# Reassignment of the PSUM banks that hold the second block's FOX value projection, between the differential and FOX attention passes

A Trainium2 kernel in raw Bass, reviewed for correctness before it was run.

## The reference

~~~python
import jax, jax.numpy as jnp
from jax import lax
import numpy as np
import math
D_MODEL = 1024
BATCH = 1
SEQ = 512
DEPTH = 1
PLE_DIM = 256
MLA_HEADS = 4
QK_NOPE_DIM = 128
QK_ROPE_DIM = 64
QK_HEAD_DIM = QK_NOPE_DIM + QK_ROPE_DIM
V_HEAD_DIM = 128
Q_LORA_RANK = 256
KV_LORA_RANK = 128
ROPE_THETA = 10000.0
MLA_WIDTH = MLA_HEADS * V_HEAD_DIM
Q_BLOCK = 128
MLSTM_HEADS = 4
MLSTM_HEAD_DIM = 128
MLSTM_WIDTH = MLSTM_HEADS * MLSTM_HEAD_DIM
CONV_WIDTH = 4
CHUNK = 64
D_MIX = MLA_WIDTH + MLSTM_WIDTH
IN_SIZES = (Q_LORA_RANK, KV_LORA_RANK, QK_ROPE_DIM, MLSTM_WIDTH, MLSTM_WIDTH, MLSTM_WIDTH, MLSTM_WIDTH, MLSTM_HEADS, MLSTM_HEADS)
D_IN = sum(IN_SIZES)
D_FF = ((8 * D_MODEL + 3 * 256 - 1) // (3 * 256)) * 256
EPS = 1e-6
def rms_norm(x, g):
    xf = x.astype(jnp.float32)
    y = xf * lax.rsqrt(jnp.mean(xf * xf, axis=-1, keepdims=True) + EPS)
    return (y * g.astype(jnp.float32)).astype(x.dtype)
def split_cols(z, sizes):
    offs = np.cumsum(sizes)[:-1].tolist()
    return jnp.split(z, offs, axis=-1)
def rope_cos_sin(positions):
    inv_freq = ROPE_THETA ** (-jnp.arange(0, QK_ROPE_DIM, 2, dtype=jnp.float32) / QK_ROPE_DIM)
    ang = positions.astype(jnp.float32)[..., None] * inv_freq
    return jnp.cos(ang), jnp.sin(ang)
def apply_rope(t, cos, sin):
    tf = t.astype(jnp.float32)
    t1, t2 = tf[..., :QK_ROPE_DIM // 2], tf[..., QK_ROPE_DIM // 2:]
    return jnp.concatenate([t1 * cos - t2 * sin, t2 * cos + t1 * sin], axis=-1).astype(t.dtype)
def causal_mla(q, k, v):
    B, S, H, _ = q.shape
    nb = S // Q_BLOCK
    qb = (q * (QK_HEAD_DIM ** -0.5)).reshape(B, nb, Q_BLOCK, H, QK_HEAD_DIM).transpose(1, 0, 3, 2, 4)
    key_pos = jnp.arange(S)
    def one_block(args):
        q_blk, blk = args
        s = jnp.einsum('bhqd,bkhd->bhqk', q_blk, k).astype(jnp.float32)
        q_pos = blk * Q_BLOCK + jnp.arange(Q_BLOCK)
        s = jnp.where(key_pos[None, :] <= q_pos[:, None], s, -jnp.inf)
        pr = jax.nn.softmax(s, axis=-1).astype(v.dtype)
        return jnp.einsum('bhqk,bkhv->bqhv', pr, v)
    out = lax.map(one_block, (qb, jnp.arange(nb)))
    return out.transpose(1, 0, 2, 3, 4).reshape(B, S, H * V_HEAD_DIM)
def causal_dwconv(t, w, b):
    S = t.shape[1]
    tp = jnp.pad(t, ((0, 0), (CONV_WIDTH - 1, 0), (0, 0)))
    acc = b
    for j in range(CONV_WIDTH):
        acc = acc + w[j] * tp[:, j:j + S]
    return acc
def mlstm_chunkwise(q, k, v, i_pre, f_pre):
    out_dtype = q.dtype
    B, S, NH, DH = q.shape
    nc = S // CHUNK
    f32 = jnp.float32
    def chunks4(t):
        return t.astype(f32).reshape(B, nc, CHUNK, NH, DH).transpose(1, 0, 3, 2, 4)
    def chunks3(t):
        return t.astype(f32).reshape(B, nc, CHUNK, NH).transpose(1, 0, 3, 2)
    qc_all = chunks4(q)
    kc_all = chunks4(k) * (DH ** -0.5)
    vc_all = chunks4(v)
    ic_all = chunks3(i_pre)
    fc_all = jax.nn.log_sigmoid(chunks3(f_pre))
    tril = jnp.tril(jnp.ones((CHUNK, CHUNK), dtype=bool))
    def step(carry, xs):
        C, n, m = carry
        qc, kc, vc, ic, fc = xs
        b = jnp.cumsum(fc, axis=-1)
        g = b[..., -1]
        d = b[..., :, None] - b[..., None, :] + ic[..., None, :]
        d = jnp.where(tril, d, -jnp.inf)
        m_inter = b + m[..., None]
        m_j = jnp.maximum(m_inter, d.max(axis=-1))
        s = jnp.einsum('bhld,bhsd->bhls', qc, kc) * jnp.exp(d - m_j[..., None])
        inter = jnp.exp(m_inter - m_j)
        num = jnp.einsum('bhls,bhsv->bhlv', s, vc) + inter[..., None] * jnp.einsum('bhld,bhdv->bhlv', qc, C)
        den = s.sum(axis=-1) + inter * jnp.einsum('bhld,bhd->bhl', qc, n)
        h = num / jnp.maximum(jnp.abs(den), jnp.exp(-m_j))[..., None]
        a = g[..., None] - b + ic
        m_new = jnp.maximum(g + m, a.max(axis=-1))
        decay = jnp.exp(g + m - m_new)
        w = jnp.exp(a - m_new[..., None])
        C_new = decay[..., None, None] * C + jnp.einsum('bhs,bhsd,bhsv->bhdv', w, kc, vc)
        n_new = decay[..., None] * n + jnp.einsum('bhs,bhsd->bhd', w, kc)
        return (C_new, n_new, m_new), h
    init = (jnp.zeros((B, NH, DH, DH), f32), jnp.zeros((B, NH, DH), f32), jnp.zeros((B, NH), f32))
    _, h = lax.scan(step, init, (qc_all, kc_all, vc_all, ic_all, fc_all))
    return h.transpose(1, 0, 3, 2, 4).reshape(B, S, NH, DH).astype(out_dtype)
def first_inputs(seed: int = 0) -> dict:
    key = jax.random.key(seed)
    ks = jax.random.split(key, 26)
    f32 = jnp.float32
    def nrm(k, shape, scale):
        return jax.random.normal(k, shape, f32) * scale
    def gain(k, shape):
        return 1.0 + 0.05 * jax.random.normal(k, shape, f32)
    L = DEPTH
    x = nrm(ks[0], (BATCH, SEQ, D_MODEL), 1.0)
    p = nrm(ks[1], (DEPTH, BATCH, SEQ, PLE_DIM), 1.0)
    offset = jax.random.randint(ks[2], (BATCH, 1), 0, 1024, dtype=jnp.int32)
    positions = (offset + jnp.arange(SEQ, dtype=jnp.int32)[None, :]).astype(jnp.int32)
    return {
        "x": x,
        "p": p,
        "positions": positions,
        "attn_pre_norm": gain(ks[3], (L, D_MODEL)),
        "attn_post_norm": gain(ks[4], (L, D_MODEL)),
        "w_in": nrm(ks[5], (L, D_MODEL, D_IN), D_MODEL ** -0.5),
        "q_norm": gain(ks[6], (L, Q_LORA_RANK)),
        "kv_norm": gain(ks[7], (L, KV_LORA_RANK)),
        "w_uq": nrm(ks[8], (L, Q_LORA_RANK, MLA_HEADS * QK_HEAD_DIM), Q_LORA_RANK ** -0.5),
        "w_ukv": nrm(ks[9], (L, KV_LORA_RANK, MLA_HEADS * (QK_NOPE_DIM + V_HEAD_DIM)), KV_LORA_RANK ** -0.5),
        "conv_w": nrm(ks[10], (L, CONV_WIDTH, 2 * MLSTM_WIDTH), CONV_WIDTH ** -0.5),
        "conv_b": nrm(ks[11], (L, 2 * MLSTM_WIDTH), 0.02),
        "gate_bias_i": nrm(ks[12], (L, MLSTM_HEADS), 0.1),
        "gate_bias_f": 3.0 + nrm(ks[13], (L, MLSTM_HEADS), 0.5),
        "mlstm_norm": gain(ks[14], (L, MLSTM_WIDTH)),
        "w_out": nrm(ks[15], (L, D_MIX, D_MODEL), D_MIX ** -0.5),
        "ffn_pre_norm": gain(ks[16], (L, D_MODEL)),
        "ffn_post_norm": gain(ks[17], (L, D_MODEL)),
        "w_gate": nrm(ks[18], (L, D_MODEL, D_FF), D_MODEL ** -0.5),
        "w_up": nrm(ks[19], (L, D_MODEL, D_FF), D_MODEL ** -0.5),
        "w_down": nrm(ks[20], (L, D_FF, D_MODEL), D_FF ** -0.5),
        "w_ple_proj": nrm(ks[21], (L, PLE_DIM, D_MODEL), PLE_DIM ** -0.5),
        "w_ple_gate": nrm(ks[22], (L, D_MODEL, D_MODEL), D_MODEL ** -0.5),
    }
def first_block(x, p, positions, attn_pre_norm, attn_post_norm, w_in, q_norm, kv_norm, w_uq, w_ukv,
              conv_w, conv_b, gate_bias_i, gate_bias_f, mlstm_norm, w_out, ffn_pre_norm, ffn_post_norm,
              w_gate, w_up, w_down, w_ple_proj, w_ple_gate):
    B, S, _ = x.shape
    cos, sin = rope_cos_sin(positions)
    hd = (B, S, MLSTM_HEADS, MLSTM_HEAD_DIM)
    h = x
    for i in range(DEPTH):
        u = rms_norm(h, attn_pre_norm[i])
        c_q, c_kv, k_rope, m_q, m_k, m_v, m_o, m_i, m_f = split_cols(u @ w_in[i], IN_SIZES)
        q = (rms_norm(c_q, q_norm[i]) @ w_uq[i]).reshape(B, S, MLA_HEADS, QK_HEAD_DIM)
        kv = (rms_norm(c_kv, kv_norm[i]) @ w_ukv[i]).reshape(B, S, MLA_HEADS, QK_NOPE_DIM + V_HEAD_DIM)
        q_nope, q_pe = q[..., :QK_NOPE_DIM], q[..., QK_NOPE_DIM:]
        k_nope, v = kv[..., :QK_NOPE_DIM], kv[..., QK_NOPE_DIM:]
        q_pe = apply_rope(q_pe, cos[:, :, None], sin[:, :, None])
        k_pe = apply_rope(k_rope, cos, sin)[:, :, None]
        q = jnp.concatenate([q_nope, q_pe], axis=-1)
        k = jnp.concatenate([k_nope, jnp.broadcast_to(k_pe, (B, S, MLA_HEADS, QK_ROPE_DIM))], axis=-1)
        mla_out = causal_mla(q, k, v)
        qk = jax.nn.silu(causal_dwconv(jnp.concatenate([m_q, m_k], axis=-1), conv_w[i], conv_b[i]))
        mq, mk = qk[..., :MLSTM_WIDTH], qk[..., MLSTM_WIDTH:]
        hm = mlstm_chunkwise(mq.reshape(hd), mk.reshape(hd), m_v.reshape(hd),
                             m_i + gate_bias_i[i], m_f + gate_bias_f[i])
        hm = rms_norm(hm, mlstm_norm[i].reshape(MLSTM_HEADS, MLSTM_HEAD_DIM)).reshape(B, S, MLSTM_WIDTH)
        mlstm_out = jax.nn.sigmoid(m_o) * hm
        mix = jnp.concatenate([mla_out, mlstm_out], axis=-1) @ w_out[i]
        h = h + rms_norm(mix, attn_post_norm[i])
        f = rms_norm(h, ffn_pre_norm[i])
        f = (jax.nn.silu(f @ w_gate[i]) * (f @ w_up[i])) @ w_down[i]
        h = h + rms_norm(f, ffn_post_norm[i])
        h = h + jax.nn.sigmoid(h @ w_ple_gate[i]) * (p[i] @ w_ple_proj[i])
    return h
DIFF_HEADS = 4
DIFF_HEAD_DIM = 64
DIFF_WIDTH = DIFF_HEADS * 2 * DIFF_HEAD_DIM
FOX_HEADS = 8
FOX_HEAD_DIM = 64
FOX_WIDTH = FOX_HEADS * FOX_HEAD_DIM
MIX_WIDTH = DIFF_WIDTH + FOX_WIDTH
IN_COLS = 3 * DIFF_WIDTH + 3 * FOX_WIDTH + FOX_HEADS
D_FF_2 = 4 * D_MODEL
N_BUCKETS = 32
MAX_DISTANCE = 128
NEG = -1e30
def rmsnorm(x, g):
    xf = x.astype(jnp.float32)
    y = xf * lax.rsqrt(jnp.mean(xf * xf, axis=-1, keepdims=True) + EPS)
    return (y * g.astype(jnp.float32)).astype(x.dtype)
def t5_bucket(dist):
    max_exact = N_BUCKETS // 2
    d = jnp.maximum(dist, 1).astype(jnp.float32)
    large = max_exact + (jnp.log(d / max_exact) / math.log(MAX_DISTANCE / max_exact)
                         * (N_BUCKETS - max_exact))
    large = jnp.minimum(large.astype(jnp.int32), N_BUCKETS - 1)
    return jnp.where(dist < max_exact, dist, large)
def token_mixer(h, w_in, b_f, lam_q1, lam_k1, lam_q2, lam_k2, subln_g, rel_bias, lambda_init):
    B, S, _ = h.shape
    proj = h @ w_in
    o = 0
    dq = proj[..., o:o + DIFF_WIDTH].reshape(B, S, 2 * DIFF_HEADS, DIFF_HEAD_DIM); o += DIFF_WIDTH
    dk = proj[..., o:o + DIFF_WIDTH].reshape(B, S, 2 * DIFF_HEADS, DIFF_HEAD_DIM); o += DIFF_WIDTH
    dv = proj[..., o:o + DIFF_WIDTH].reshape(B, S, DIFF_HEADS, 2 * DIFF_HEAD_DIM); o += DIFF_WIDTH
    fq = proj[..., o:o + FOX_WIDTH].reshape(B, S, FOX_HEADS, FOX_HEAD_DIM); o += FOX_WIDTH
    fk = proj[..., o:o + FOX_WIDTH].reshape(B, S, FOX_HEADS, FOX_HEAD_DIM); o += FOX_WIDTH
    fv = proj[..., o:o + FOX_WIDTH].reshape(B, S, FOX_HEADS, FOX_HEAD_DIM); o += FOX_WIDTH
    f_logit = proj[..., o:o + FOX_HEADS].astype(jnp.float32) + b_f.astype(jnp.float32)
    cum = jnp.cumsum(jax.nn.log_sigmoid(f_logit), axis=1)
    cum_k = jnp.transpose(cum, (0, 2, 1))
    lam = (jnp.exp(jnp.sum(lam_q1.astype(jnp.float32) * lam_k1.astype(jnp.float32)))
           - jnp.exp(jnp.sum(lam_q2.astype(jnp.float32) * lam_k2.astype(jnp.float32)))
           + lambda_init)
    dist_bias = rel_bias[t5_bucket(jnp.arange(S))]
    kpos = jnp.arange(S)
    nb = S // Q_BLOCK
    def to_blocks(a):
        return jnp.swapaxes(a.reshape(B, nb, Q_BLOCK, *a.shape[2:]), 0, 1)
    def block(args):
        i, qd, qf, cq = args
        qpos = i * Q_BLOCK + jnp.arange(Q_BLOCK)
        rel = qpos[:, None] - kpos[None, :]
        causal = rel >= 0
        sd = jnp.einsum('bqhd,bkhd->bhqk', qd, dk).astype(jnp.float32) * (DIFF_HEAD_DIM ** -0.5)
        bias = jnp.transpose(dist_bias[jnp.maximum(rel, 0)], (2, 0, 1)).astype(jnp.float32)
        sd = sd.reshape(B, DIFF_HEADS, 2, Q_BLOCK, S) + bias[:, None]
        pd = jax.nn.softmax(jnp.where(causal, sd, NEG), axis=-1)
        ad = pd[:, :, 0] - lam * pd[:, :, 1]
        od = jnp.einsum('bhqk,bkhe->bqhe', ad.astype(dv.dtype), dv)
        od = rmsnorm(od, subln_g) * (1.0 - lambda_init)
        sf = jnp.einsum('bqhd,bkhd->bhqk', qf, fk).astype(jnp.float32) * (FOX_HEAD_DIM ** -0.5)
        sf = sf + jnp.transpose(cq, (0, 2, 1))[..., :, None] - cum_k[..., None, :]
        pf = jax.nn.softmax(jnp.where(causal, sf, NEG), axis=-1)
        of = jnp.einsum('bhqk,bkhd->bqhd', pf.astype(fv.dtype), fv)
        return jnp.concatenate([od.reshape(B, Q_BLOCK, DIFF_WIDTH),
                                of.reshape(B, Q_BLOCK, FOX_WIDTH)], axis=-1)
    out = lax.map(block, (jnp.arange(nb), to_blocks(dq), to_blocks(fq), to_blocks(cum)))
    return jnp.swapaxes(out, 0, 1).reshape(B, S, MIX_WIDTH)
def second_inputs(seed: int = 0) -> dict:
    key = jax.random.key(seed)
    ks = jax.random.split(key, 20)
    f32 = jnp.float32
    nrm = lambda k, shape, s: jax.random.normal(k, shape, f32) * s
    return {
        "x": jax.random.normal(ks[0], (BATCH, SEQ, D_MODEL), f32),
        "ln_attn_pre": 1.0 + nrm(ks[1], (DEPTH, D_MODEL), 0.05),
        "w_in": nrm(ks[2], (DEPTH, D_MODEL, IN_COLS), D_MODEL ** -0.5),
        "b_f": 2.0 + nrm(ks[3], (DEPTH, FOX_HEADS), 0.1),
        "lam_q1": nrm(ks[4], (DEPTH, DIFF_HEAD_DIM), 0.1),
        "lam_k1": nrm(ks[5], (DEPTH, DIFF_HEAD_DIM), 0.1),
        "lam_q2": nrm(ks[6], (DEPTH, DIFF_HEAD_DIM), 0.1),
        "lam_k2": nrm(ks[7], (DEPTH, DIFF_HEAD_DIM), 0.1),
        "subln_g": 1.0 + nrm(ks[8], (DEPTH, 2 * DIFF_HEAD_DIM), 0.05),
        "rel_bias": nrm(ks[9], (N_BUCKETS, DIFF_HEADS), 0.5),
        "w_out": nrm(ks[10], (DEPTH, MIX_WIDTH, D_MODEL), MIX_WIDTH ** -0.5),
        "ln_attn_post": 1.0 + nrm(ks[11], (DEPTH, D_MODEL), 0.05),
        "ln_mlp_pre": 1.0 + nrm(ks[12], (DEPTH, D_MODEL), 0.05),
        "w_up": nrm(ks[13], (DEPTH, D_MODEL, D_FF_2), D_MODEL ** -0.5),
        "w_down": nrm(ks[14], (DEPTH, D_FF_2, D_MODEL), D_FF_2 ** -0.5),
        "ln_mlp_post": 1.0 + nrm(ks[15], (DEPTH, D_MODEL), 0.05),
    }
def second_block(x, ln_attn_pre, w_in, b_f, lam_q1, lam_k1, lam_q2, lam_k2, subln_g, rel_bias,
              w_out, ln_attn_post, ln_mlp_pre, w_up, w_down, ln_mlp_post):
    for l in range(DEPTH):
        lambda_init = 0.8 - 0.6 * math.exp(-0.3 * l)
        h = rmsnorm(x, ln_attn_pre[l])
        mix = token_mixer(h, w_in[l], b_f[l], lam_q1[l], lam_k1[l], lam_q2[l], lam_k2[l],
                          subln_g[l], rel_bias, lambda_init)
        x = x + rmsnorm(mix @ w_out[l], ln_attn_post[l])
        h = rmsnorm(x, ln_mlp_pre[l])
        u = jnp.square(jax.nn.relu(h @ w_up[l]))
        x = x + rmsnorm(u @ w_down[l], ln_mlp_post[l])
    return x
def setup_inputs(seed=0):
    out = dict(first_inputs(seed))
    for name, value in second_inputs(seed + 1).items():
        if name != "x":
            out[name + "_2"] = value
    return out
def reference(
    x, p, positions, attn_pre_norm, attn_post_norm, w_in, q_norm, kv_norm, w_uq, w_ukv, conv_w,
    conv_b, gate_bias_i, gate_bias_f, mlstm_norm, w_out, ffn_pre_norm, ffn_post_norm, w_gate,
    w_up, w_down, w_ple_proj, w_ple_gate, ln_attn_pre_2, w_in_2, b_f_2, lam_q1_2, lam_k1_2,
    lam_q2_2, lam_k2_2, subln_g_2, rel_bias_2, w_out_2, ln_attn_post_2, ln_mlp_pre_2, w_up_2,
    w_down_2, ln_mlp_post_2,
):
    x = first_block(
        x, p, positions, attn_pre_norm, attn_post_norm, w_in, q_norm, kv_norm, w_uq, w_ukv,
        conv_w, conv_b, gate_bias_i, gate_bias_f, mlstm_norm, w_out, ffn_pre_norm,
        ffn_post_norm, w_gate, w_up, w_down, w_ple_proj, w_ple_gate,
    )
    return second_block(
        x, ln_attn_pre_2, w_in_2, b_f_2, lam_q1_2, lam_k1_2, lam_q2_2, lam_k2_2, subln_g_2,
        rel_bias_2, w_out_2, ln_attn_post_2, ln_mlp_pre_2, w_up_2, w_down_2, ln_mlp_post_2,
    )
_drawn_inputs = setup_inputs
def setup_inputs(seed=0):
    import zlib
    import numpy as np
    out = dict(_drawn_inputs(seed))
    spreads = {}
    factors = {'q_norm': 4.841,
     'kv_norm': 2.756,
     'conv_b': 14.835,
     'gate_bias_i': 200.0,
     'b_f_2': 48.032,
     'lam_q1_2': 200.0,
     'lam_k1_2': 4.229,
     'lam_q2_2': 120.336,
     'lam_k2_2': 21.592,
     'subln_g_2': 2.743,
     'mlstm_norm': 5.226}
    for name, (base, spread) in spreads.items():
        noise = np.random.default_rng([zlib.crc32(name.encode()), seed]).standard_normal(out[name].shape)
        drawn = base * np.exp(spread * noise) if base else spread * noise
        out[name] = __import__('jax').numpy.asarray(drawn.astype(out[name].dtype))
    for name, factor in factors.items():
        out[name] = (out[name] * factor).astype(out[name].dtype)
    return out
~~~

## The kernel before

This version passed the check below.

Parts that the change does not touch are left out, as marked.

~~~python
import math
from contextlib import ExitStack
import numpy as np
import concourse.bass as bass
from concourse import mybir
F32 = mybir.dt.float32
F32R = mybir.dt.float32r
I32 = mybir.dt.int32
ALU = mybir.AluOpType
ACT = mybir.ActivationFunctionType
AXIS_X = mybir.AxisListType.X
P = 128
S = 512
ST = S // P
D = 1024
KD = D // P
EPS = 1e-6
NEG = -1e30
Q_RANK, KV_RANK, ROPE, NOPE, MLA_V, MLA_H = 256, 128, 64, 128, 128, 4
ML_H, ML_D, ML_W, TAPS = 4, 128, 512, 4
FF1 = 2816
KF1 = FF1 // P
PLE = 256
C_KV, C_ROPE = Q_RANK, Q_RANK + KV_RANK
C_MQ = C_ROPE + ROPE
C_MK, C_MV, C_MO, C_MI = (C_MQ + n * ML_W for n in (1, 2, 3, 4))
C_MF = C_MI + ML_H
MLA_SCALE = float(np.float32((NOPE + ROPE) ** -0.5))
ML_SCALE = float(np.float32(ML_D ** -0.5))
GATE_F_ROW = 32
DF_H, DF_D, FX_H, FX_D = 4, 64, 8, 64
# ... lines 32 to 34 left out
LAMBDA_INIT = 0.8 - 0.6 * math.exp(-0.3 * 0)
DF_SCALE = DF_D ** -0.5
FX_SCALE = FX_D ** -0.5
BUCKETS, MAX_DISTANCE = 32, 128
BIAS_W = 2 * P
DOWN = 2.0 ** -32
CLAMP = 2.0 ** 58
OVERFLOWS = 2.0 ** 28.5
SMALLEST = 2.0 ** -50
WARM = 4
SLAB = 8
CONV = [f"m{c}{h}" for h in range(ML_H) for c in "qk"]
DENSE = [f"m{c}{h}" for h in range(ML_H) for c in "qko"]
PHASES = [("mv", 4), ("rg", 1), ("cq0", 1), ("cq1", 1), ("ckv", 1)] + [(key, 1) for key in DENSE] + [
          ("exp0", 1), ("exp1", 1), ("exp2", 1), ("out1", KD), ("glu_rest", 2 * KF1 - 4), ("down1", 3 * KD), ("proj", 2), ("ple", KD),
          ("dq0", 1), ("dk0", 1), ("dv", 4), ("dq1", 1), ("dk1", 1), ("dq2", 1), ("dk2", 1), ("dq3", 1), ("dk3", 1),
          ("fq0", 1), ("fk0", 1), ("gates2", 1), ("fq1", 1), ("fk1", 1), ("fv", 4),
          ("fq2", 1), ("fk2", 1), ("fq3", 1), ("fk3", 1), ("out2a", KD // 2), ("out2b", KD // 2),
          ("up_0_rest", HALF2 - 4), ("down_0", 2 * KD), ("up_1", HALF2), ("down_1", 2 * KD)]
GROUP = 4
# ... lines 55 to 61 left out
FIRST = {"glu": [0, 1, 2, 3], "up": [4, 5, 6, 7]}
FIRST_AT, NASIDE = 16, 8
# ... lines 64 to 67 left out
COLS, NCOLS = {}, 0
# ... lines 69 to 75 left out
NORMS = ([("attn_pre", KD, KD - 1), ("cq", 2, 0), ("ckv", 1, 0), ("ml", ML_H, 0)]
# ... lines 77 to 90 left out
ADDS = {name: a for name, _, a in NORMS}
SQUARES = {name: n for name, n, _ in NORMS}
BY_POOL = {"mlp_post_2": (0, 1, 2, 4, 5, 6), "mlp_post_2_b": (0, 1, 2, 4, 5)}
HALVED = ("attn_post", "post_2", "mlp_post_2")
EARLY, LATE = slice(0, S // 2), slice(S // 2, S)
PARTS = (EARLY, LATE)
# ... lines 97 to 101 left out
SPLITS = ([f"mv{t}" for t in range(ST)] + ["kpe0", "kpe1", "r"] + CONV[0:2] + ["cq0", "cq1", "ckv"] + CONV[2:]
          + ["qpe0"] + [f"v{t}" for t in range(ST)] + ["kn0", "qn0", "kn1", "qn1", "qpe1", "kn2", "kn3", "qn2", "qn3"] + ["p0", "p1"]
          + ["dq0", "dk0"] + [f"bias{h}" for h in range(4)] + [f"dv{t}" for t in range(ST)]
          + ["dq1", "dk1", "dq2", "dk2", "dq3", "dk3", "fq0", "fk0", "fq1", "fk1"]
          + ["ncum"] + [f"fv{t}" for t in range(ST)] + ["fq2", "fk2", "fq3", "fk3"])
SPLIT_NO = {name: n for n, name in enumerate(SPLITS)}
ATTN = ["ml", "mla", "df", "fx"]
PASSES = {"first": ("ml", "mla"), "df": ("df",), "fx": ("fx",)}
HEADS = {"ml": ML_H, "mla": MLA_H, "df": DF_H, "fx": FX_H}
PER_UNIT = {"ml": (2, 1), "mla": (1, 1), "df": (2, 2), "fx": (1, 1)}
# ... lines 112 to 124 left out
EXPANSIONS = {0: "qpe0", 1: "qpe1", 3: "v0", 5: "v1", 7: "v2", 8: "v3", 10: "kn0", 11: "qn0", 13: "kn1", 14: "qn1",
              16: "qpe2", 17: "qpe3", 19: "kn2", 20: "kn3", 21: "qn2", 23: "qn3"}
EXPANDED = list(EXPANSIONS.values())
EXPANSION_SLAB = {key: ("exp0", "exp1", "exp2")[(key in ("kn0", "kn1", "kn2", "kn3", "qn0", "qn1")) + 2 * (key in ("qpe2", "qpe3", "qn2", "qn3"))]
                  for key in EXPANDED}
EXPANSION_BLOCK = {"qpe0": 0, "qpe1": 2, "v0": 4, "v1": 4, "v2": 4, "v3": 4, "kn0": 0, "kn1": 1, "kn2": 2, "kn3": 3, "qn0": 4, "qn1": 6,
                   "qpe2": 0, "qpe3": 2, "qn2": 4, "qn3": 6}
LAST_EXPANSION = ("v3", "kn3", "qn3")
ML_STAT, ML_SPREAD = 24, 26
FILLS = {"first": ({step: (key, 0, KD) for step, key in EXPANSIONS.items()}
                   | {ML_STAT: ("mlstat", 0, KD)} | {ML_SPREAD + h: (f"mlnorm{h}", 0, KD) for h in range(ML_H)}
                   | {32: ("out1_0", 4, 6), 33: ("out1_0", 6, 8), 34: ("out1_1", 4, 6), 35: ("out1_1", 6, 8)}),
         "df": (halves("dk1", 0, 1) | halves("dq2", 2, 3) | halves("dk2", 4, 5) | halves("dq3", 6, 7) | halves("dk3", 8, 9)
                | halves("fq0", 10, 11) | halves("fk0", 12, 13) | halves("gates2", 14, 15) | halves("fq1", 16, 17) | halves("fk1", 18, 19)),
         "fx": (quarters("fq2", 0) | quarters("fk2", 4) | quarters("fq3", 8) | quarters("fk3", 12)
                | eighth(0, 16) | eighth(1, 18) | eighth(2, 20) | eighth(3, 23) | eighth(4, 25) | eighth(5, 28) | eighth(6, 31) | eighth(7, 34))}
FIRST_CONVERT = {3: "exp0", 9: "exp1", 22: "exp2"}
ROTARY_SPLIT = {3: 0, 19: 1}
SECOND_OUT = 24
ASIDE_HI, ASIDE_LO = 34, 35
def fill_begun(a, step):
    f = FILLS[a].get(step)
    return f[0] if f and f[1] == 0 else None
def fill_ended(a, step):
    f = FILLS[a].get(step)
    return f[0] if f and f[2] == (KD // 2 if f[0][:2] == "oa" else KD) else None
PROJECTED = ["dq0", "dk0", "dq1", "dk1", "dq2", "dk2", "dq3", "dk3", "fq0", "fk0", "fq1", "fk1", "fq2", "fk2", "fq3", "fk3"]
SCORE0, EXP0, UNIT0, HEAD0 = {}, {}, {}, {}
_s = _e = _u = _h = 0
for _name in ATTN:
    SCORE0[_name], EXP0[_name], UNIT0[_name], HEAD0[_name] = _s, _e, _u, _h
    _s += HEADS[_name] * ST * PER_UNIT[_name][0]
    _e += HEADS[_name] * ST * PER_UNIT[_name][1]
    _u += HEADS[_name] * ST
    _h += HEADS[_name] if _name != "ml" else 0
NEXP = _e
FX_SPLIT = {1: HEAD0["fx"], 3: HEAD0["fx"] + 1, 5: HEAD0["fx"] + 2, 6: HEAD0["fx"] + 3, 7: HEAD0["fx"] + 4}
LAG_EXP, LAG_NORM = 1, 2
LAG_T, LAG_LO, LAG_PV = ({g: lag + (g == "fx") for g in PASSES} for lag in (3, 4, 5))
LAG_HEAD = {a: LAG_PV[g] + ST for g in PASSES for a in PASSES[g]}
LAG_TAIL = {g: LAG_PV[g] + 1 for g in PASSES}
DF_SPREAD_BANKS = (0, 1, 2, 7)
CONVERT_BEFORE = {1: 7, 2: 8, 4: 9, 6: 10, 8: 11, 10: 12}
PAIR_START, PAIR_COLS = (0, 3 * P), 11 * P
MIX_HI, MIX_LO, SET = 0, 8, 16
QH, QL, KH, KL, VH, VL, ROWS, SEL, BIAS = (SET + n for n in (0, 4, 8, 12, 16, 20, 24, 26, 12))
A_QPE, A_KPE_H, A_KPE_L = (SET + 25, SET + 29, SET + 8, SET + 12), SET + 27, SET + 28
RANK, RANK_LOW = (0, 1, 2), (8, 9, 10)
RANK_RAW, RANK_SQ = (4, 5, 6), (12, 13, 14)
ML_KEPT, ML_SQ = (4, 5, 6, 7), (12, 13, 14, 11)
POS, TURNS = 15, 7
SIN, COS = POS, TURNS
ARENA = SET + 30
HALF = P // 2
def df_tiles(h):
    first = SET + 6 * (h % 2)
    return {"q": (first, first + 1), "k": (first + 2, first + 3), "low": (first + 4, first + 5)}
FX_TILES = [{"q": (40, 41), "one": (42, 43), "k": (44, 45), "low": (12, 13)},
            {"q": (16, 17), "one": (18, 19), "k": (20, 21), "low": (14, 15)},
            {"q": (22, 23), "one": (24, 25), "k": (26, 27), "low": (28, 29)},
            {"q": (40, 41), "one": (42, 43), "k": (44, 45), "low": (30, 31)}]
def head_rows(j):
    return slice(j * HALF, (j + 1) * HALF)
def operand_tiles(key):
    h = int(key[2])
    return (df_tiles(h) if key[0] == "d" else FX_TILES[h])[key[1]]
def low_tiles(key):
    h = int(key[2])
    return (df_tiles(h) if key[0] == "d" else FX_TILES[h])["low"]
PROB, MO, TMP, SSUM, SQ, RSTD, NTILES = 0, 4, 8, 10, 11, 13, 14
SECOND_FILL_BANK, SECOND_FILLS = 6, ("qpe3", "kn3", "qn3", "mlnorm0", "mlnorm2", "fk2", "fk3", "oa1", "oa3", "oa5", "oa7")
PT_BANKS, STAT_BANK = {"ml": (3, 4), "mla": (3, 4), "df": (3, 4), "fx": (2, 3, 4)}, 7
SCORE_BANKS = {"ml": (0, 1, 2, 6), "mla": (0, 1, 2), "df": (0, 1, 2, 6), "fx": (0, 1)}
ML_SCORES = {}
for _u in range(ML_H * ST):
    for _j in range(1 if _u % ST < ST // 2 else 2):
        ML_SCORES[_u, _j] = SCORE_BANKS["ml"][len(ML_SCORES) % len(SCORE_BANKS["ml"])]
CTX_BANKS = {"ml": (5,), "mla": (5,), "df": (5,), "fx": (5,)}
def at(n, it, per):
    return it * per + n
def at_head(a, step, lag):
    first = 0
    for other in PASSES[a] if a in PASSES else PASSES["first"]:
        if other == a:
            break
        first += HEADS[other]
    h = (step - lag) // ST - first
    return h if step >= lag and (step - lag) % ST == 0 and 0 <= h < HEADS[a] else None
def ml_products(i):
    first = S // 2 if i < ST // 2 else 0
    return slice(first, first + (i + 1) * P)
def first_turn(it):
    return isinstance(it, int) and it == 0
def plan_psum(sem):
    uses, freed = {}, {}
    def use(key, bank, full, free, turns=1, step=0):
        uses[key] = (bank, freed.get(bank), full)
        freed[bank] = (free[0], free[1] + (turns - 1) * step)
    def slab(name, n=0):
        return (sem.slab_used, SLAB0[name] + n + 1)
    def split(name):
        return (sem.operand_lo, SPLIT_NO[name] + 1)
    def stat(name, used, value, bank_of=STAT_BANK):
        n = NORM_NO[name]
        use(("stat", name), bank_of, (sem.stat_ready, n + 1), (sem.root_done, n + 1))
        use(("spread", name), bank_of, (sem.spread_ready, n + 1), (used, value))
    def fill(key):
        own = SECOND_FILL_BANK if key in SECOND_FILLS else STAT_BANK
        if key[:2] == "oa":
            m = int(key[2])
            filled = (sem.slab_used, SLAB0["out2a"] + m // 2 + 1) if m % 2 else (sem.part_ready, m // 2 + 1)
            use(key, own, filled, (sem.part_kept, m + 1))
        elif key == "gates2":
            use(key, STAT_BANK, slab(key), (sem.forget_in, 1))
        elif key in EXPANDED:
            n = EXPANDED.index(key)
            filled = slab(EXPANSION_SLAB[key]) if key in LAST_EXPANSION else (sem.expanded, sum(k not in LAST_EXPANSION for k in EXPANDED[:n + 1]))
            use(key, own, filled, (sem.rope_read, 2 + int(key[3])) if key[:3] == "qpe" else split(key))
        elif key == "mlstat":
            use(("stat", "ml"), STAT_BANK, (sem.stat_ready, NORM_NO["ml"] + 1), (sem.ml_mean, 1))
        elif key[:6] == "mlnorm":
            h = int(key[6])
            filled = (sem.spread_ready, NORM_NO["ml"] + 1) if h == ML_H - 1 else (sem.ml_spread, h + 1)
            use(("spread", f"ml{h}"), own, filled, (sem.head_normed, h + 1))
        else:
            use(key, own, slab(key), (sem.projected, PROJECTED.index(key) + 1))
    def attention(g):
        for step in range(units_of(g) + LAG_TAIL[g]):
            if fill_begun(g, step) and fill_begun(g, step) not in SECOND_FILLS:
                fill(fill_begun(g, step))
        for v in range(units_of(g)):
            a, u = unit_at(g, v)
            per, _ = PER_UNIT[a]
            for j in range(per):
                n = SCORE0[a] + per * u + j
                if a == "ml" and j == 1:
                    free = (sem.gated, u + 1)
                else:
                    free = (sem.exp_done, EXP0[a] + PER_UNIT[a][1] * u + j + 1)
                if a != "ml":
                    use(("score", a, u, j), SCORE_BANKS[a][(per * u + j) % len(SCORE_BANKS[a])], (sem.score_ready, n + 1), free)
                elif (u, 1) in ML_SCORES:
                    use(("score", a, u, j), ML_SCORES[u, j], (sem.score_ready, n + 1), free)
                elif j == 0:
                    use(("score", a, u, 0), ML_SCORES[u, 0], (sem.score_ready, n + 1), (sem.gated, u + 1))
                else:
                    uses["score", a, u, 1] = (ML_SCORES[u, 0], None, (sem.score_ready, n + 1))
            n = UNIT0[a] + u
            use(("pT", a, u), PT_BANKS[a][n % len(PT_BANKS[a])], (sem.pT_ready, n + 1), (sem.pT_lo, n + 1))
            if u % ST == ST - 1:
                n = HEAD0[a] + u // ST
                free = {"ml": (sem.sq_done, SQ0["ml"] + u // ST + 1), "df": (sem.ctx_read, u // ST + 1),
                        "fx": (sem.ctx_summed, u // ST + 1) if u // ST < FX_H - 1 else (sem.mix_lo, FX_SPLIT[FX_H - 1] + 1)}
                use(("ctx", a, u // ST), CTX_BANKS[a][u // ST % len(CTX_BANKS[a])], (sem.ctx_ready, (UNIT0[a] + u + 1) // 2), free.get(a, (sem.mix_lo, n + 1)))
    def second_fills(g):
        for step in range(units_of(g) + LAG_TAIL[g]):
            if fill_begun(g, step) in SECOND_FILLS:
                fill(fill_begun(g, step))
    for t in range(ST):
        use(f"mv{t}", t, slab("mv", 3), split(f"mv{t}"))
    stat("attn_pre", sem.rstd_copied, 1)
    use("rg", 4, slab("rg"), (sem.rope_read, 1))
    use("lambda", 6, (sem.lambda_ready, 1), (sem.lambda_exp, 1))
    for n, name in enumerate(("cq0", "cq1", "ckv")):
        use(name, (5, 6, 0)[n], slab(name), (sem.rank_copied, n + 1))
    for n, name in enumerate(DENSE):
        if n == 1:
            stat("cq", sem.rank_scaled, 2)
            stat("ckv", sem.rank_scaled, 3, 4)
        taken = (sem.gate_in, n // 3 + 1) if name[1] == "o" else (sem.conv_in, CONV.index(name) + 1)
        use(name, (1, 2, 3, 5, 6, 0, 1, 2, 3, 0, 6, 5)[n], slab(name), taken)
    use("gate_cols", 4, (sem.gate_cols_ready, 1), (sem.gate_cols_done, 1))
    use("bias", STAT_BANK, (sem.bias_ready, 1), (sem.bias_row, 1))
    attention("first")
    second_fills("first")
    for m in range(KD - 2):
        use(("out1", m, 0), 1 + m % 2, (sem.slab_used, used_by(OUT1, m)), (sem.out_copied, m + 1))
    for m in (KD - 2, KD - 1):
        use(("out1", m, 0), 1 + m % 2, (sem.part_done, m - KD + 3), (sem.out_copied, m + 1))
    for m in (KD - 2, KD - 1):
        use(("out1", m, 1), 4 + m % 2, (sem.slab_used, used_by(OUT1, m)), (sem.out_copied, m + 3))
    stat("attn_post", sem.y_scaled, Y0["attn_post"] + KD)
    stat("attn_post_b", sem.y_scaled, Y0["attn_post_b"] + KD, 6)
    def glu_free(i):
        return (sem.gate_scaled if i % 2 == 0 else sem.up_scaled, i // 2 + 1)
    for i in range(GROUP):
        use(("first", "glu", i), i, (sem.group_done, 1), glu_free(i))
    stat("ffn_pre", sem.rstd_copied, 2)
    for n in range(GROUP, 3 * GROUP):
        use(("next", "glu", n), (4, 5, 6, 0, 1, 2, 3, 4)[n - GROUP], (sem.slab_used, SLAB0["glu"] + n + 1), glu_free(n))
    for i in range(4):
        use(("glu", i), (5, 6, 2, 3)[i], (sem.slab_used, SLAB0["glu"] + i + 1), glu_free(i), KF1 // 2, 2)
    for i in range(2):
        use(("down1", i), i, (sem.slab_used, SLAB0["down1"] + 3 * i + 3), (sem.out_copied, KD + 2 + i + 1), 4, 2)
    stat("ffn_post", sem.y_scaled, Y0["ffn_post"] + KD)
    for n in range(KD):
        use(f"proj{n}", (2, 3, 4, 5, 6, 0, 1, 2)[n], (sem.slab_used, SLAB0["proj"] + n // 4 + 1), (sem.proj_done, n + 1))
    for m in range(KD):
        use(("ple", m), (3, 4, 5, 6, 0, 1, 3, 4)[m], (sem.slab_used, SLAB0["ple"] + max(GROUP, m + 1)), (sem.ple_sigmoid, m + 1))
    stat("pre_2", sem.rstd_copied, 3)
    for n, name in enumerate(("dq0", "dk0", "dq1")):
        use(name, (5, 6, 4)[n], slab(name), (sem.projected, n + 1))
    for t in range(ST):
        use(f"dv{t}", t, slab("dv", 3), split(f"dv{t}"))
    attention("df")
    n = NORM_NO["df"]
    use(("stat", "df"), STAT_BANK, (sem.stat_ready, n + 1), (sem.root_done, n + 1))
    for t in range(ST):
        use(f"fv{t}", (3, 4, 6, 5)[t], slab("fv", 3), split(f"fv{t}"))
    for h in range(DF_H):
        filled = (sem.spread_ready, n + 1) if h == DF_H - 1 else (sem.df_spread, h + 1)
        use(("spread", f"df{h}"), DF_SPREAD_BANKS[h], filled, (sem.head_normed, ML_H + h + 1))
    attention("fx")
    second_fills("fx")
    for m in range(KD // 2):
        filled = (sem.slab_used, used_by(OUT2B, m // 2)) if m % 2 else (sem.rest_ready, m // 2 + 1)
        use(("ob", m, 0), m % 2, filled, (sem.out_summed, m + 1))
    for m in range(KD // 2, KD):
        use(("ob", m, 0), (2, 3, 6, 4)[m - KD // 2], (sem.rest_ready, m - KD // 2 + 3), (sem.out_summed, m + 1))
    for m in range(KD // 2, KD):
        filled = (sem.slab_used, used_by(OUT2B, m // 2)) if m % 2 else (sem.rest_ready, m // 2 + 5)
        use(("ob", m, 1), (5, 2, 3, 6)[m - KD // 2], filled, (sem.out_summed, m + 5))
    stat("post_2", sem.y_scaled, Y0["post_2"] + KD)
    stat("post_2_b", sem.y_scaled, Y0["post_2_b"] + KD, 6)
    for half in range(2):
        if half == 0:
            for i in range(GROUP):
                use(("first", "up", i), (0, 1, 4, 5)[i], (sem.group_done, 2), (sem.relu_done, i + 1))
            stat("mlp_pre_2", sem.rstd_copied, 4)
            for n in range(GROUP, 3 * GROUP):
                use(("next", "up", n), (2, 3, 6, 0, 1, 4, 5, 2)[n - GROUP], (sem.slab_used, SLAB0["up_0"] + n + 1), (sem.relu_done, n + 1))
        for i in range(2):
            use(("up", half, i), (1, 4)[i], (sem.slab_used, SLAB0[f"up_{half}"] + i + 1),
                (sem.relu_done, half * HALF2 + i + 1), HALF2 // 2, 2)
        for i in range(2):
            use(("down", half, i), 2 + i, (sem.slab_used, SLAB0[f"down_{half}"] + 2 * i + 2),
                (sem.half_copied if half == 0 else sem.half_added, i + 1), 4, 2)
    use(("last", 0), 4, (sem.part_done, 3), (sem.half_added, KD))
    use(("last", 1), 5, (sem.slab_used, NSLABS), (sem.half_added, KD + 1))
    stat("mlp_post_2", sem.y_scaled, Y0["mlp_post_2"] + KD)
    stat("mlp_post_2_b", sem.y_scaled, Y0["mlp_post_2_b"] + KD, 6)
    return uses
class Semaphores:
    def __init__(self, new):
        self.slab_hi = new("slab_hi")
        self.slab_lo = new("slab_lo")
        self.slab_used = new("slab_used")
        self.aside_hi = new("aside_hi")
        self.aside_lo = new("aside_lo")
        self.cols_loaded = new("cols_loaded")
        self.square_loaded = new("square_loaded")
        self.square_cast = new("square_cast")
        self.table_zero = new("table_zero")
        self.warm_set = new("warm_set")
        self.lambda_product = new("lambda_product")
        self.lambda_ready = new("lambda_ready")
        self.lambda_exp = new("lambda_exp")
        self.sq_done = new("sq_done")
        self.ssum_done = new("ssum_done")
        self.stat_ready = new("stat_ready")
        self.root_done = new("root_done")
        self.rstd_done = new("rstd_done")
        self.spread_ready = new("spread_ready")
        self.rstd_copied = new("rstd_copied")
        self.u_hi = new("u_hi")
        self.u_lo = new("u_lo")
        self.h_done = new("h_done")
        self.pool_added = new("pool_added")
        self.y_scaled = new("y_scaled")
        self.out_copied = new("out_copied")
        self.gate_rows = new("gate_rows")
        self.gate_abs = new("gate_abs")
        self.gate_log = new("gate_log")
        self.gate_cols_ready = new("gate_cols_ready")
        self.gate_cols_done = new("gate_cols_done")
        self.least_done = new("least_done")
        self.gate_scanned = new("gate_scanned")
        self.r_done = new("r_done")
        self.conv_start = new("conv_start")
        self.conv_in = new("conv_in")
        self.conv_done = new("conv_done")
        self.conv_silu = new("conv_silu")
        self.operand_hi = new("operand_hi")
        self.operand_lo = new("operand_lo")
        self.out_gate = new("out_gate")
        self.gate_in = new("gate_in")
        self.score_ready = new("score_ready")
        self.negmax_done = new("negmax_done")
        self.exp_done = new("exp_done")
        self.gated = new("gated")
        self.probs_ready = new("probs_ready")
        self.pT_ready = new("pT_ready")
        self.pT_hi = new("pT_hi")
        self.pT_lo = new("pT_lo")
        self.ctx_ready = new("ctx_ready")
        self.ctx_scaled = new("ctx_scaled")
        self.head_normed = new("head_normed")
        self.mix_hi = new("mix_hi")
        self.ctx_taken = new("ctx_taken")
        self.ctx_summed = new("ctx_summed")
        self.mix_lo = new("mix_lo")
        self.rank_copied = new("rank_copied")
        self.rank_scaled = new("rank_scaled")
        self.pos_loaded = new("pos_loaded")
        self.angle_reduced = new("angle_reduced")
        self.angle_abs = new("angle_abs")
        self.rope_tables = new("rope_tables")
        self.rope_read = new("rope_read")
        self.rope_added = new("rope_added")
        self.silu_done = new("silu_done")
        self.gate_scaled = new("gate_scaled")
        self.up_scaled = new("up_scaled")
        self.hidden_scaled = new("hidden_scaled")
        self.hidden_hi = new("hidden_hi")
        self.hidden_lo = new("hidden_lo")
        self.p_loaded = new("p_loaded")
        self.proj_done = new("proj_done")
        self.ple_sigmoid = new("ple_sigmoid")
        self.ple_scaled = new("ple_scaled")
        self.onehot_loaded = new("onehot_loaded")
        self.projected = new("projected")
        self.expanded = new("expanded")
        self.ml_stat = new("ml_stat")
        self.ml_mean = new("ml_mean")
        self.ml_spread = new("ml_spread")
        self.ml_hi = new("ml_hi")
        self.ml_lo = new("ml_lo")
        self.bias_ready = new("bias_ready")
        self.bias_row = new("bias_row")
        self.bias_stored = new("bias_stored")
        self.bias_loaded = new("bias_loaded")
        self.forget_row = new("forget_row")
        self.forget_abs = new("forget_abs")
        self.forget_log = new("forget_log")
        self.forget_cum = new("forget_cum")
        self.relu_done = new("relu_done")
        self.relu_scaled = new("relu_scaled")
        self.half_copied = new("half_copied")
        self.half_added = new("half_added")
        self.act_step = new("act_step")
        self.dve_step = new("dve_step")
        self.out_stored = new("out_stored")
        self.forget_in = new("forget_in")
        self.part_ready = new("part_ready")
        self.part_kept = new("part_kept")
        self.rest_ready = new("rest_ready")
        self.out_summed = new("out_summed")
        self.part_done = new("part_done")
        self.group_done = new("group_done")
        self.df_spread = new("df_spread")
        self.df_stat = new("df_stat")
        self.ctx_read = new("ctx_read")
        self.sel_set = new("sel_set")
        self.bias_near = new("bias_near")
        self.fox_query = new("fox_query")
def build(nc, xT, pT_in, pos_in, cols_in, square_in, onehot_in, relb_in, stream, out):
    scratch = nc.dram_tensor("bias_rows", [DF_H, S], F32, kind="Internal").ap()
    with ExitStack() as ctx:
        def sb(name, shape, dt):
            return ctx.enter_context(nc.sbuf_tensor(name, shape, dt))
        h_sb = sb("residual", [P, KD, S], F32)
        u_at = nc.sbuf_base
        u_hi, u_lo = sb("u_hi", [P, KD, S], F32R), sb("u_lo", [P, KD, S], F32R)
        arena_at = nc.sbuf_base
        arena = sb("arena", [P, ARENA, S], F32R)
        part = nc.alloc_sbuf_tensor_at("part", [P, KD, S], F32, offset=u_at + -u_at % 32)
        early = nc.alloc_sbuf_tensor_at("early", [P, SET, S], F32, offset=arena_at + -arena_at % 32)
        aside_raw = nc.alloc_sbuf_tensor_at("aside_raw", [P, 4 * GROUP, S], F32, offset=arena_at + -arena_at % 32 + FIRST_AT * S * 4)
        kept = early[:, MIX_HI + 4:MIX_HI + 4 + DF_H]
        tiles_at = nc.sbuf_base
        tiles = sb("tiles", [P, NTILES, S], F32)
        forget_rows = nc.alloc_sbuf_tensor_at("forget_rows", [P, S], F32R, offset=tiles_at + -tiles_at % 32 + SSUM * S * 4)
        probsT = sb("probsT", [P, 2, PAIR_COLS], F32R)
        raw = sb("raw_slab", [P, 2, SLAB * P], F32)
        w_hi, w_lo = sb("w_hi", [P, 2, SLAB * P], F32R), sb("w_lo", [P, 2, SLAB * P], F32R)
        square = sb("square", [P, 3, P], F32)
        square_r = sb("square_r", [P, 3, P], F32R)
        cols = sb("cols", [P, NCOLS], F32)
        negmax = sb("negmax", [P, NEXP], F32)
        rowsum = sb("rowsum", [P, NEXP], F32)
        rowinv = negmax
        rstds = sb("rstds", [P, NRSTD, ST], F32)
        roots = rstds
        small = sb("small", [P, 2 * ML_H * ST + 9], F32)
        warm = small[:, 2 * ML_H * ST + 8:2 * ML_H * ST + 9]
        neg_m, exp_m = small[:, 0:ML_H * ST], small[:, ML_H * ST:2 * ML_H * ST]
        lam_prod, lam_exp, lam, root_table, sub_gain, lam_inv = (
            small[:, 2 * ML_H * ST + c:2 * ML_H * ST + c + n] for c, n in ((0, 2), (2, 2), (4, 1), (5, 1), (6, 1), (7, 1)))
        bank = [ctx.enter_context(nc.psum_tensor(f"bank{n}", [P, S], F32)) for n in range(8)]
        ident = square[:, 0]
        ident_r, mask_r, flip_r = (square_r[:, n] for n in range(3))
        def t(n):
            return tiles[:, n]
        def ar(n):
            return arena[:, n]
        def col(name, n=0):
            return cols[:, COLS[name] + n:COLS[name] + n + 1]
        sem = Semaphores(lambda name: ctx.enter_context(nc.semaphore(name)))
        uses = plan_psum(sem)
        aside_loaded = [ctx.enter_context(nc.semaphore(f"aside_loaded{n}")) for n in range(GROUP)]
        slab_loaded = [ctx.enter_context(nc.semaphore(f"slab_loaded{n}")) for n in range(2)]
        key_twice = [ctx.enter_context(nc.semaphore(f"key_twice{h}")) for h in range(DF_H)]
        fox_query_set = [ctx.enter_context(nc.semaphore(f"fox_query_set{p}")) for p in range(FX_H // 2)]
        fox_key_set = [ctx.enter_context(nc.semaphore(f"fox_key_set{p}")) for p in range(FX_H // 2)]
        fox_rows_set = [ctx.enter_context(nc.semaphore(f"fox_rows_set{h}")) for h in range(FX_H)]
        x_loaded = [ctx.enter_context(nc.semaphore(f"x_loaded{k}")) for k in range(KD)]
        def full(eng, key, it=0, step=0):
            b, _, (filled, value) = uses[key]
            eng.wait_ge(filled, at(value, it, step))
# ... lines 534 to 589 left out
        def _(sp):
# ... lines 591 to 640 left out
            for n in range(turn, SLAB0["out2b"]):
# ... lines 642 to 645 left out
                for p in range(FX_H // 2):
                    if n == SLAB0[f"fq{p}"] + 3:
                        fox_query(p)
                    elif n == SLAB0[f"fk{p}"] + 3:
                        fox_key(p)
                if n == SLAB0["fv"] + 4:
                    fox_rows()
            for n in OUT2B[:2]:
# ... lines 654 to 711 left out
        def _(pe):
# ... lines 713 to 1141 left out
            for n in range(KD // 2):
                slot = arrived("fv", n)
                for k in (2 * n, 2 * n + 1):
                    for i in range(ST):
                        o = claim(f"fv{i}") if k == 0 else bank[uses[f"fv{i}"][0]]
                        x = [part_[:, k, i * P:(i + 1) * P] for part_ in (u_hi, u_lo)]
                        last = three(o[:, :], x, slab(0, slot, (k % 2) * ST, S), k == 0, k == KD - 1)
# ... lines 1149 to 1260 left out
        def _(act):
# ... lines 1262 to 1644 left out
            attention("df", {"df": softmax_exp("df")}, lambda step: None, df_filled)
            slab_hi(SLAB0["fv"])
            act.wait_ge(sem.forget_abs, 1)
            e_row, l_row = tiles[0:FX_H, PROB + 1], tiles[0:FX_H, PROB + 2]
# ... lines 1649 to 1651 left out
            for h in range(DF_H):
# ... lines 1653 to 1655 left out
                nc.scalar.activation(t(SQ + h % 2), kept[:, h], ACT.Square).then_inc(sem.sq_done, 1)
            slab_hi(SLAB0["fv"] + 1)
            n = NORM_NO["df"]
            o = full(act, ("stat", "df"))
# ... lines 1660 to 1663 left out
            operand_hi("ncum", forget_rows[HALF:HALF + FX_H, :], tiles[0:FX_H, PROB + 3])
            slab_hi(SLAB0["fv"] + 2)
            for h in range(DF_H):
                act.wait_ge(sem.head_normed, ML_H + h + 1)
                nc.scalar.activation(ar(MIX_HI + h), t(TMP + h % 2), ACT.Copy).then_inc(sem.mix_hi, 1)
            slab_hi(SLAB0["fv"] + 3)
            for i in range(ST):
                operand_hi(f"fv{i}", fx_value_parts(i)[0], fx_bank(full(act, f"fv{i}")), rstds[:, RSTD0["pre_2"], i:i + 1])
            def fx_filled(key):
                if key[:2] != "oa":
# ... lines 1674 to 1774 left out
        def _(dve):
# ... lines 1776 to 1882 left out
            def post_norm_by_parts(name, gain, r, pre_gain, between):
                for c, part_ in enumerate(PARTS):
# ... lines 1885 to 1912 left out
                    lower(KD - 1)
            def attention(g, normalise, maxima, head, taken, split=None, convert=None):
                units, unit0 = units_of(g), UNIT0[PASSES[g][0]]
                for step in range(units + LAG_TAIL[g]):
# ... lines 1917 to 1934 left out
                    if step < units:
                        a, n = unit_at(g, step)
                        if a in maxima:
                            maxima[a](n)
                    if key and split:
                        split(key)
                    key = fill_begun(g, step)
                    if convert:
# ... lines 1943 to 2348 left out
            nc.vector.tensor_copy(forget_rows[:, :], col("zero").to_broadcast([P, S]))
            slab_lo(SLAB0["fv"])
            dve.wait_ge(sem.forget_row, 1)
            stt(a, f, -1.0, f, ALU.mult, ALU.max).then_inc(sem.forget_abs, 1)
            dve.wait_ge(sem.forget_log, 1)
            link(stt(a, f, 0.0, l, ALU.min, ALU.subtract))
            nc.vector.tensor_tensor_scan(f, zero, a, 0.0, ALU.add, ALU.subtract).then_inc(sem.forget_cum, 1)
            slab_lo(SLAB0["fv"] + 1)
            inverse_root("df")
            dve.wait_ge(sem.operand_hi, SPLIT_NO["ncum"] + 1)
            low(forget_rows[GATE_F_ROW:GATE_F_ROW + FX_H, :], f, forget_rows[rows, :])
            low(forget_rows[HALF + GATE_F_ROW:HALF + GATE_F_ROW + FX_H, :], f, forget_rows[rows, :]).then_inc(sem.operand_lo, 1)
            slab_lo(SLAB0["fv"] + 2)
            def df_normed(h):
                factor = full(dve, ("spread", f"df{h}"))
# ... lines 2364 to 2366 left out
            for h in range(DF_H):
                mix_low(HEAD0["df"] + h, slice(0, P), h, t(TMP + h % 2))
                if h + 2 < DF_H:
                    dve.wait_ge(sem.mix_lo, HEAD0["df"] + h + 1)
                    df_normed(h + 2)
            slab_lo(SLAB0["fv"] + 3)
            for i in range(ST):
                hi, lo = fx_value_parts(i)
                operand_lo(f"fv{i}", lo, fx_bank(bank[uses[f"fv{i}"][0]]), hi, rstds[:, RSTD0["pre_2"], i:i + 1])
            def fx_taken(key):
                if key[:2] != "oa":
# ... lines 2378 to 2594 left out
def kernel(**inputs):
# ... lines 2596 to 2614 left out
    args = [nc.dram_tensor(f"in_{name}", a.shape, mybir.dt.from_np(a.dtype), kind="ExternalInput").ap() for name, a in arrays.items()]
    args.append(nc.dram_tensor("out_hT", (D, S), F32, kind="ExternalOutput").ap())
# ... lines 2617 to 2620 left out
~~~

## The change

The FOX value projection accumulates four row tiles, `fv0` to `fv3`, over four weight slabs while the differential heads are being normalised. The change moves these accumulators to banks 2, 6, 3 and 4. The first two tiles can then start in score banks that the differential pass has already drained, and none of them has to wait for the context bank 5. The bank plan derives all release waits from its table, so only the bank tuple is edited.

~~~diff
--- before.py
+++ after.py
@@ -329,9 +329,9 @@
     attention("df")
     n = NORM_NO["df"]
     use(("stat", "df"), STAT_BANK, (sem.stat_ready, n + 1), (sem.root_done, n + 1))
     for t in range(ST):
-        use(f"fv{t}", (3, 4, 6, 5)[t], slab("fv", 3), split(f"fv{t}"))
+        use(f"fv{t}", (2, 6, 3, 4)[t], slab("fv", 3), split(f"fv{t}"))
     for h in range(DF_H):
         filled = (sem.spread_ready, n + 1) if h == DF_H - 1 else (sem.df_spread, h + 1)
         use(("spread", f"df{h}"), DF_SPREAD_BANKS[h], filled, (sem.head_normed, ML_H + h + 1))
     attention("fx")
~~~

## The check

The check is the build for the chip, then a run in the instruction-level simulator with its race detector on. The run must end, and the outputs must be finite and agree with the reference within bounds. The ways it can end:

A. it passes
B. a data race: two accesses to the same memory (SBUF, PSUM or DRAM) that nothing orders, a PSUM bank conflict among them
C. a semaphore race: a wait that different increments can meet, or an increment or clear that is not ordered with a wait and can change what the wait sees
D. deadlock or hang: instructions wait on each other for ever, whether the build finds the cycle, the simulator stops, or the run times out
E. NaN or inf turns up in an output or on the way
F. wrong values: finite, but they differ from the reference by more than the check allows
G. a read of memory that was never written or still holds another tile's data, or an access out of bounds
H. the build refuses the kernel: no space, an operand or instruction that the hardware rules do not allow, or a check of the builder such as low-precision accumulation
I. the chip stops the program with an error

## The review, before the run

The edit changes only where `fv0..fv3` live. Semaphore targets, shapes, operands and arithmetic stay the same. What can break is the release chain that `plan_psum` builds, because `use` records `freed.get(bank)` as the wait of the next key on that bank.

**Claims of the four tiles.**
- `fv0` on bank 2 and `fv1` on bank 6 follow `df` scores (`SCORE_BANKS["df"] = (0, 1, 2, 6)`) and wait on `exp_done`. Those counts are reached in the `df` pass, which ACT finishes before `slab_hi(SLAB0["fv"])`. Safe.
- `fv2` on bank 3 and `fv3` on bank 4 follow `pT` (`PT_BANKS["df"] = (3, 4)`) and wait on `pT_lo`, which also belongs to the finished `df` pass. Safe.
- Bank 5 is no longer used here. The first `fx` context then waits on the `df` context's `ctx_read`. Safe.

**Users after the tiles, in the `fx` pass.** `pT` uses 2, 3 and 4, second fills use 6, scores use 0 and 1. Those on 3, 4 and 6 wait on `operand_lo` of an `fv` tile, which precedes the `fx` loop in DVE's order. Safe.

**Bank 2 between the two passes.** This place deserves the least trust. Directly after the `fv` loop the plan places the differential spreads with `DF_SPREAD_BANKS = (0, 1, 2, 7)`, which is unchanged. The old `fv` banks (3, 4, 6, 5) were disjoint from these. The new set shares bank 2: `fv0` and `("spread", "df2")`.

The plan now gives `("spread", "df2")` the release of `fv0`, `split("fv0")`, which is `operand_lo >= SPLIT_NO["fv0"] + 1`. Counting `SPLITS`, `ncum` is number 54 and `fv0` is 55, so the wait is for 56. After the `ncum` increment the semaphore stands at 55. No later split runs before `fv0`, since `fq2` and `fk2` belong to the `fx` fills.

DVE issues the 56th increment in this order:
1. `slab_lo(SLAB0["fv"] + 2)`.
2. The head loop. Its trip h = 0 ends in `df_normed(2)`, which starts with `full(dve, ("spread", "df2"))`, that is `df_spread >= 3`. Trip h = 1 does the same for head 3.
3. `slab_lo(SLAB0["fv"] + 3)`.
4. `operand_lo("fv0", ...)`.

So DVE needs PE's third spread before it can reach the increment that PE's claim of that spread awaits. PE waits for `operand_lo` 56 while DVE waits for `df_spread` 3. ACT waits in `act.wait_ge(sem.head_normed, ML_H + h + 1)` for 7 at h = 2, ahead of `slab_hi(SLAB0["fv"] + 3)`.

Moving the spread within PE's stream cannot help. `fv0` is full only at `slab("fv", 3)`, and its release, `operand_lo("fv0", ...)`, is step 4, after the spread was consumed. The claim at `k == 0` opens bank 2 at the first slab, so the two lifetimes necessarily overlap.

**If the spread were not claimed.** PE's code for the spreads is in the part left out. Every visible PE allocation that begins an accumulation uses `claim`. Without it, a spread would write bank 2 while `fv0` is partial. By the Trainium skill's PSUM page, a starting matmul clears the accumulate bits of the whole bank in the quadrants it writes, so the later `fv0` slabs would overwrite the partial sum. That would not be a pass.

**Other spreads.** `df0` and `df1` wait on score drains of banks 0 and 1. `df3` on bank 7 waits on `root_done` from `("stat", "df")`. None of these is affected.

**Other failure kinds.** No new tensor is created and no bank index is out of range. All tiles remain [128, 512] fp32 in one bank. Both ACT's `full(act, f"fv{i}")` and DVE's `bank[uses[f"fv{i}"][0]]` follow the table, so no reader keeps an old bank number. No semaphore changes its increments.

Chances: A 4%, B 4%, C 1%, D 87%, E 1%, F 2%, G 0.5%, H 0.3%, I 0.2%.

Forecast: D

## The result

The version deadlocked.

~~~text
DeadlockException: Deadlock detected!
simulate(): machine quiescent with 56 timeline(s) still parked — deadlock:
  core 0 I-211: parked on SemWait { wait: SyncWait { sync_type: semaphore, id: 101, ant_name: Some("slab_lo"), wait_mode: sem_ge_imm, wait_value: Some(127), wait_reg: None }, receive_overhead_ns: 0 }
  core 0 I-354: parked on SemWait { wait: SyncWait { sync_type: semaphore, id: 138, ant_name: Some("operand_hi"), wait_mode: sem_ge_imm, wait_value: Some(60), wait_reg: None }, receive_overhead_ns: 35 }
  core 0 I-355: parked on DeviceAcquire { device: Engine { engine: Pool, component: WAIT_STAGE }, role: OTHER, parts: DeviceParts { mask: 65535, mode: 0 } }
  core 0 I-357: parked on DeviceAcquire { device: Engine { engine: Pool, component: WAIT_STAGE }, role: OTHER, parts: DeviceParts { mask: 65535, mode: 0 } }
  core 0 I-358: parked on DeviceAcquire { device: Engine { engine: Pool, component: WAIT_STAGE }, role: OTHER, parts: DeviceParts { mask: 65535, mode: 0 } }
  core 0 I-360: parked on DeviceAcquire { device: Engine { engine: Pool, component: WAIT_STAGE }, role: OTHER, parts: DeviceParts { mask: 65535, mode: 0 } }
  core 0 I-362: parked on DeviceAcquire { device: Engine { engine: Pool, component: WAIT_STAGE }, role: OTHER, parts: DeviceParts { mask: 65535, mode: 0 } }
  core 0 I-364: parked on DeviceAcquire { device: Engine { engine: Pool, component: WAIT_STAGE }, role: OTHER, parts: DeviceParts { mask: 65535, mode: 0 } }
  core 0 I-366: parked on DeviceAcquire { device: Engine { engine: Pool, component: WAIT_STAGE }, role: OTHER, parts: DeviceParts { mask: 65535, mode: 0 } }
  core 0 I-368: parked on DeviceAcquire { device: Engine { engine: Pool, component: WAIT_STAGE }, role: OTHER, parts: DeviceParts { mask: 65535, mode: 0 } }
  core 0 I-376: parked on DeviceAcquire { device: Engine { engine: Pool, component: ISSUE_QUEUE }, role: OTHER, parts: DeviceParts { mask: 65535, mode: 0 } }
  core 0 I-4033: parked on DeviceAcquire { device: Engine { engine: PE, component: WAIT_STAGE }, role: OTHER, parts: DeviceParts { mask: 65535, mode: 0 } }
  core 0 I-4033: parked on SemWait { wait: SyncWait { sync_type: semaphore, id: 139, ant_name: Some("operand_lo"), wait_mode: sem_ge_imm, wait_value: Some(56), wait_reg: None }, receive_overhead_ns: 29 }
  core 0 I-4034: parked on DeviceAcquire { device: Engine { engine: PE, component: WAIT_STAGE }, role: OTHER, parts: DeviceParts { mask: 65535, mode: 0 } }
  core 0 I-4035: parked on DeviceAcquire { device: Engine { engine: PE, component: 
~~~

## The repair

A later version passed the same check. Against the failing version:

~~~diff
--- before.py
+++ after.py
@@ -157,19 +157,19 @@
     _e += HEADS[_name] * ST * PER_UNIT[_name][1]
     _u += HEADS[_name] * ST
     _h += HEADS[_name] if _name != "ml" else 0
 NEXP = _e
 FX_SPLIT = {1: HEAD0["fx"], 3: HEAD0["fx"] + 1, 5: HEAD0["fx"] + 2, 6: HEAD0["fx"] + 3, 7: HEAD0["fx"] + 4}
 LAG_EXP, LAG_NORM = 1, 2
 LAG_T, LAG_LO, LAG_PV = ({g: lag + (g == "fx") for g in PASSES} for lag in (3, 4, 5))
 LAG_HEAD = {a: LAG_PV[g] + ST for g in PASSES for a in PASSES[g]}
 LAG_TAIL = {g: LAG_PV[g] + 1 for g in PASSES}
-DF_SPREAD_BANKS = (0, 1, 2, 7)
+DF_SPREAD_BANKS = (0, 1, 5, 7)
 CONVERT_BEFORE = {1: 7, 2: 8, 4: 9, 6: 10, 8: 11, 10: 12}
 PAIR_START, PAIR_COLS = (0, 3 * P), 11 * P
 MIX_HI, MIX_LO, SET = 0, 8, 16
 QH, QL, KH, KL, VH, VL, ROWS, SEL, BIAS = (SET + n for n in (0, 4, 8, 12, 16, 20, 24, 26, 12))
 A_QPE, A_KPE_H, A_KPE_L = (SET + 25, SET + 29, SET + 8, SET + 12), SET + 27, SET + 28
 RANK, RANK_LOW = (0, 1, 2), (8, 9, 10)
 RANK_RAW, RANK_SQ = (4, 5, 6), (12, 13, 14)
 ML_KEPT, ML_SQ = (4, 5, 6, 7), (12, 13, 14, 11)
 POS, TURNS = 15, 7
~~~

## Why

**The fault.** The change sets `use(f"fv{t}", (2, 6, 3, 4)[t], ...)` and leaves `DF_SPREAD_BANKS = (0, 1, 2, 7)` as it was. The old value banks (3, 4, 6, 5) had no bank in common with the spreads. The new ones share bank 2, between `fv0` and `("spread", "df2")`.

`use` stores `freed.get(bank)` as the wait of the next key on that bank. `plan_psum` places the `fv` tiles first and the spreads directly after them. The claim of `("spread", "df2")` therefore inherits the release of `fv0`, which is `split("fv0")`, or `operand_lo >= SPLIT_NO["fv0"] + 1`. In `SPLITS`, counted from zero, `ncum` is 54 and `fv0` is 55, so the wait is for 56. This is the PE wait in the message: `operand_lo` with value 56.

**The order on each engine.**
- DVE raises `operand_lo` to 55 with the `ncum` rows. It then runs `slab_lo(SLAB0["fv"] + 2)` and enters the head loop.
- In trip h = 0 that loop calls `df_normed(2)`, whose first line is `full(dve, ("spread", "df2"))`, a wait for `df_spread >= 3`.
- Only after the loop come `slab_lo(SLAB0["fv"] + 3)` and `operand_lo("fv0", ...)`, which would make the count 56.
- PE must pass its claim of bank 2 before it can produce the third spread, and that claim waits for 56.

So DVE's wait on the spread stands before the increment that PE's claim needs. The spread that DVE needs stands behind that claim. Neither can move.

Other waits follow from the cycle. ACT has `act.wait_ge(sem.head_normed, ML_H + h + 1)`, which is 7 at h = 2, ahead of `slab_hi(SLAB0["fv"] + 3)`. The wait for `operand_hi` 60, printed just ahead of the queued Pool entries and so probably Pool's, is for `fq2` (number 59 from zero), a split that comes after all four `fv` splits.

**The repair.** The single changed line, `DF_SPREAD_BANKS = (0, 1, 5, 7)`, removes the cycle, and the run that passed shows it. The spreads and the value tiles are disjoint again.
- `("spread", "df2")` now follows the last `df` context on bank 5. It waits for `ctx_read` 4, a release that does not depend on any `fv` split.
- The next user of bank 2 is an `fx` `pT`, which waits for `operand_lo` 56. DVE issues that increment before its `fx` pass.
- The first `fx` context on bank 5 now waits for `head_normed` 7, a value that ACT already waits for in its own head loop, before its `fx` pass.

This is a cure and not a silenced check: the circular dependence is gone, and the value tiles keep the banks the change gave them. No other line was altered.

**What the evidence does not settle.** The printed message is cut off before any entry that names DVE or ACT, so their parking places come from the code. The place of the spreads in PE's stream is not fixed by the code above. The wait for `slab_lo` 127 belongs to the slab stream, but it cannot be tied to one slab, because the numbering in `SLAB0` is among the lines left out.

## On a chip

It would hang on a chip too, since the cycle is made of real semaphore waits in the fixed order of the PE and DVE programs, not of a checker's rule. This rests on the code and on the Trainium skill's page "Debugging Trainium Hangs", which lists an unsatisfiable set of semaphore waits among the causes of a hang; the chip was not run.

## The review in hindsight

The review was right about both the cause and the letter. The deciding step was to compare the new tuple with the unchanged `DF_SPREAD_BANKS` and to turn the shared bank 2 into a number. It named the wait as `operand_lo` 56, which is the value in the message, and placed DVE's `df_normed(2)` before the increment to 56.

One step left a premise unsaid: "Moving the spread within PE's stream cannot help", with "the two lifetimes necessarily overlap". A spread read before the claim of `fv0` would not overlap it. DVE reads the third spread after `slab_lo(SLAB0["fv"] + 2)`, and `w_lo` has two slots, so that case would need the third value slab lowered before PE had used the first; the waits that govern these slots are among the lines left out. The forecast did not need this, because the plan as written gives the spread the release of `fv0` wherever PE claims it.

Its remark on a spread that does not claim its bank was a fair alternative, though where the spread does write, it replaces the partial sum itself. The PE wait for 56 and the repair speak for a claim.

## What to carry to other kernels

When buffers are moved in a plan that derives each wait from the bank's previous user, list every key planned near the moved ones and look for a bank that has become shared. For each new pair, write down the inherited semaphore value. Then find, in the releasing engine's program order, whether its increment comes after that engine's wait for the very buffer being claimed. A generated wait is meant to prevent overwriting, but it does not prove that the order of the engines can satisfy it.
